# A change to a kernel

A Trainium2 kernel in raw Bass. Each change is traced through the code before it is run; then its result is given, and at the end why.

## The inputs

From the reference program:

~~~python
D_MODEL = 2048
BATCH = 1
SEQ = 256
DEPTH = 1
DEC_BATCH = 8
DEC_SEQ = 4
PAST_LEN = 1024
PAGE_SIZE = 128
HEAD_DIM = 128
A_GROUPS = ((128, 1), (512, 4), (2048, 16))
A_HPG = 2
A_HEADS = A_HPG * len(A_GROUPS)
A_QBLK = 128
B_HEADS = 4
B_BLOCK = 256
B_TOPK = 3
B_QBLK = 128
C_CHUNK = 128
C_GROUPS = 4
C_GROUP_DIM = 128
C_WIDTH = C_GROUPS * C_GROUP_DIM
D_WINDOWS = (2, 4, 8, 16)
D_GROUP_DIM = 128
D_WIDTH = len(D_WINDOWS) * D_GROUP_DIM
D_STATE = max(D_WINDOWS) - 1
D_FF = 5632
CONV_W = 3
REL_BUCKETS = 32
REL_MAX_EXACT = 16
REL_MAX_DIST = 2048
N_BIAS_HEADS = A_HEADS + B_HEADS
N_BRANCH = 4
EPS = 1e-6
NEG = -1e30
A_W = A_HEADS * HEAD_DIM
A_OUT = A_HPG * HEAD_DIM
B_W = B_HEADS * HEAD_DIM
OFF_AQ = 0
OFF_AK = OFF_AQ + A_W
OFF_AV = OFF_AK + A_W
OFF_BQ = OFF_AV + A_W
OFF_BK = OFF_BQ + B_W
OFF_BV = OFF_BK + B_W
OFF_C = OFF_BV + B_W
OFF_D = OFF_C + 2 * C_WIDTH
OFF_G = OFF_D + D_WIDTH
N_IN = OFF_G + N_BRANCH * D_MODEL
~~~

The reference program's inputs, by name, type and shape:

~~~text
x_prompt: float32 [1, 256, 2048]
x_sample: float32 [8, 4, 2048]
cache_win0: float32 [1, 8, 128, 2, 2, 128]
cache_win1: float32 [1, 8, 512, 2, 2, 128]
cache_win2: float32 [1, 8, 1024, 2, 2, 128]
cache_k: float32 [1, 80, 128, 4, 128]
cache_v: float32 [1, 80, 128, 4, 128]
page_table: int32 [8, 8]
state_pool: float32 [1, 8, 15, 512]
state_conv: float32 [1, 8, 2, 11264]
rel_bias_table: float32 [32, 10]
norm_mix_pre: float32 [1, 2048]
w_in: float32 [1, 2048, 13568]
c_ln_g: float32 [1, 512]
c_ws: float32 [1, 4, 128, 128]
c_bs: float32 [1, 4, 128]
d_w: float32 [1, 4, 128, 128]
d_scale: float32 [1, 512]
p_a: float32 [1, 256, 2048]
p_b: float32 [1, 512, 2048]
p_c: float32 [1, 512, 2048]
p_d: float32 [1, 512, 2048]
w_o: float32 [1, 2048, 2048]
norm_mix_post: float32 [1, 2048]
norm_ffn_pre: float32 [1, 2048]
w_up: float32 [1, 2048, 11264]
conv_w: float32 [1, 3, 11264]
conv_b: float32 [1, 11264]
w_down: float32 [1, 5632, 2048]
norm_ffn_post: float32 [1, 2048]
~~~

## The kernel

This version passes the check below. Parts that the changes do not touch are left out, as marked.

~~~python
from contextlib import ExitStack
import numpy as np
import concourse.bass as bass
from concourse import mybir
F32 = mybir.dt.float32
F32R = mybir.dt.float32r
I32 = mybir.dt.int32
ALU = mybir.AluOpType
ACT = mybir.ActivationFunctionType
AX = mybir.AxisListType
P = 128
D_MODEL, KC = 2048, 16
NP_TOK, NB, NT = 256, 8, 4
NS = NB * NT
TOK = NP_TOK + NS
A_HEADS, B_HEADS, HPG = 6, 4, 2
N_HEADS = A_HEADS + B_HEADS
PAST, NPG = 1024, 8
WIN_LEN = (128, 512, 1024)
WINDOW_PIECES = ((2, 0, 4), (1, 0, 2), (2, 1, 4), (0, 0, 1), (2, 2, 4), (1, 1, 2), (2, 3, 4))
BLOCK_KEYS, N_BLOCKS = 256, 4
D_WIN = (2, 4, 8, 16)
HIST = 15
D_FF = 5632
FC = D_FF // P
SCALE = 128.0 ** -0.5
EPS = 1e-6
NEG = -1e30
Q_A, K_A, V_A, Q_B, K_B, V_B, U_C, V_C, X_D, N_MIX = 0, 6, 12, 18, 22, 26, 30, 34, 38, 42
# ... lines 30 to 32 left out
N_O = 14
SEG = 4
UNIT_COLS = 512
N_RAW, N_SPLIT = 4, 2
# ... lines 37 to 41 left out
HW = 2 + NP_TOK + NB * (2 + NT)
# ... lines 43 to 46 left out
        self.sem, self.known, self.key = sem, known, key
        self.n, self.round = 0, None
    def step(self, name, by=1):
        self.n += by
        self.known[self.key, name] = (self.n, self.round)
        return by
# ... lines 53 to 58 left out
    def at(self, name, i=None, back=0):
        n, loop = self.known.get((self.key, name), (1, None))
        if loop is None:
            return n
        per = self.known.get((self.key, "per", loop), 0)
        n -= back * per
        assert n >= 0, (self.key, name)
        return n if i is None else i * per + n
def constants():
# ... lines 68 to 80 left out
    win0 = onehot(131 - i, i >= 3)
# ... lines 82 to 89 left out
    sample = np.concatenate([past, win0, win1, win2, own_causal.reshape(33, -1), own_self.reshape(33, -1)], 1)
    count = np.minimum(np.arange(16) + 1, np.array(D_WIN)[:, None])
    ramp = (np.array(D_WIN)[:, None] / count).astype(np.float32).reshape(1, 64)
# ... lines 93 to 99 stand in the diff
S_SELF = S_CAUSAL + NT * NB * NS
S_ALL = S_SELF + NT * NB * NS
def build(nc, known, d, o, ctx):
# ... lines 103 to 105 left out
    CH = TOK * 4
    R_XN = base
    R_Z = R_XN + 2 * KC * CH
    R_RAW = R_Z + 49152
    R_SPLIT = R_RAW + N_RAW * 8192
    R_M = R_SPLIT + 2 * N_SPLIT * 8192
    R_VTOK = R_M + N_O * CH
    R_U = R_VTOK + 2 * 1280 * 4 + 256
    R_SMALL = R_M + 2 * KC * CH
    assert R_U + 10240 <= R_SMALL
    def sb(name, shape, dt, at):
        return nc.alloc_sbuf_tensor_at(name, shape, dt, offset=at)
    small = [R_SMALL]
    def keep(name, shape, dt=F32):
        n = 4
        for s in shape[1:]:
            n *= s
        at = small[0]
        small[0] += (n + 31) // 32 * 32
        return sb(name, shape, dt, at)
# ... lines 126 to 153 left out
    v_tok = sb("v_tok", [P, 2, 1280], F32, R_VTOK)
    O = sb("O", [P, N_O, TOK], F32, R_M)
    oh_sample = sb("oh_sample", [65, S_ALL], F32, R_RAW)
    oh_r = sb("oh_r", [65, S_ALL], F32R, R_RAW + (S_ALL * 4 + 31) // 32 * 32)
# ... lines 158 to 176 stand in the diff
    acc = sb("acc", [P, 4, TOK], F32, R_Z + 2 * N_O * CH + 4 * CH)
    tmp = sb("tmp", [P, 4, TOK], F32, R_Z + 2 * N_O * CH + 8 * CH)
    M_hi = sb("M_hi", [P, KC, TOK], F32R, R_M)
# ... lines 180 to 193 left out
    sq_f = sb("sq_f", [P, 4, SEG, TOK], F32, R_M)
    ident = keep("ident", [P, P])
    ones = keep("ones", [P, P])
    conv = keep("conv", [P, 4, 2 * FC])
# ... lines 198 to 225 stand in the diff
    if small[0] > nc.sbuf_usable_end:
        raise ValueError(f"SBUF: {small[0]} over {nc.sbuf_usable_end}")
    NORM = {"mix_pre": 0, "mix_post": 16, "ffn_pre": 32, "ffn_post": 48, "c_ln": 64, "d_scale": 68}
    ps = nc.alloc_psum_tensor("ps", [P, 8, 512], F32)
    u_dram = nc.dram_tensor("u_dram", [N_HEADS, P, 384], F32)
    x_dram = nc.dram_tensor("x_dram", [P, KC, TOK], F32)
    def view(t, n_part, off, dims):
        a = t[:]
        return bass.AP(a.tensor, a.offset + off, [[a.ap[0][0], n_part]] + dims)
    pe = Count(sem("pe_done"), known, "pe")
    act = Count(sem("act_done"), known, "act")
    dve = Count(sem("dve_done"), known, "dve")
# ... lines 238 to 244 left out
    kv_landed = [sem(f"kv_landed{s}") for s in range(6)]
    win_landed = [[sem(f"win{w}_{x}_landed") for w in (1, 2, 0)] for x in ("keys", "values")]
# ... lines 247 to 250 left out
    keys_turned, scored = sem("keys_turned"), sem("scored")
    keys_even, keys_odd = sem("keys_even"), sem("keys_odd")
    q_put = sem("q_put")
# ... lines 254 to 262 left out
    def store(e, dst, src):
        n_stored[0] += 16
        e.dma_start(dst, src).then_inc(stored, 16)
# ... lines 266 to 273 left out
    NU = len(units)
# ... lines 275 to 290 left out
        def name(x):
            return ("last", x) if last else x
        def at(count, x, back=0):
            if not last:
                return count.at(x, i, back=back)
            return count.at(x, NB - 2) if back else count.at(("last", x))
        return name, at
    @block.sync
    def _(sp):
# ... lines 300 to 304 left out
        for name, dst, src in (
                ("nrow", nrow[0:16, :], d["norm_mix_pre"][0].rearrange("(c p) -> c p", p=P)),
                ("nrow", nrow[16:32, :], d["norm_mix_post"][0].rearrange("(c p) -> c p", p=P)),
                ("nrow", nrow[32:48, :], d["norm_ffn_pre"][0].rearrange("(c p) -> c p", p=P)),
                ("nrow", nrow[48:64, :], d["norm_ffn_post"][0].rearrange("(c p) -> c p", p=P)),
                ("nrow", nrow[64:68, :], d["c_ln_g"][0].rearrange("(c p) -> c p", p=P)),
# ... lines 311 to 313 left out
        def load(no, src):
            u, _, slot, _ = no
            if not isinstance(u, int) or u >= N_RAW:
                need = u - (N_RAW - 1)
                if not isinstance(need, int):
                    need = sp.snap(sp.to_reg(need))
# ... lines 320 to 330 left out
        for name, dst, src in (
                ("tab2", tab2[0:32, :], d["rel_bias_table"]),
                ("tab2", tab2[32:64, :], d["rel_bias_table"]),
                ("prow", prow[:, 0:3, :], d["conv_w"][0].rearrange("w (c p) -> c w p", p=P)),
                ("prow", prow[:, 3, :], d["conv_b"][0].rearrange("(c p) -> c p", p=P)),
                ("oh_prompt", oh_prompt[:, :, :], d["c_prompt"].rearrange("b (g i) -> b g i", g=4)),
# ... lines 337 to 357 left out
        for m in range(2):
            sp.wait_ge(act.sem, act.at(("k_tok", m)))
            sp.wait_ge(dve.sem, dve.at(("v_tok", m)))
            for g in range(3):
# ... lines 362 to 364 left out
                dst = o[2 + g][0, 0, t0:t0 + P]
# ... lines 366 to 371 left out
        for g in range(3):
            L = WIN_LEN[g] + (NT if g == 2 else 0)
            dst = o[9 + g][0]
# ... lines 375 to 389 left out
        for row, dst, n in ((0, 0, 32), (0, 32, 32), (32, 64, 1)):
            sp.dma_start(oh_sample[dst:dst + n, :], d["c_sample"][row:row + n, :]).then_inc(landed["oh_sample"], 16)
        sp.wait_ge(pe.sem, pe.at(("PV", NU - 1)))
        sp.wait_ge(dve.sem, dve.at(("P", NU - 1)))
        sp.wait_ge(pool.sem, pool.at("z_own"))
# ... lines 395 to 409 left out
        def next_keys(i, half):
            need = i * 8 + (4 * half + 4)
            if not isinstance(i, int):
                need = sp.snap(sp.to_reg(need))
# ... lines 414 to 416 left out
        def sample_loads(i, first, last):
# ... lines 418 to 425 left out
            if not first:
                need = used("pv_b")
                if not last:
                    need = sp.snap(sp.to_reg(need))
# ... lines 430 to 436 left out
        for half in range(2):
# ... lines 438 to 469 left out
        for c in range(7):
            nk = 13 if c < 2 * FC - 84 else 12
            r = c * TAIL
            for t, rows_out in ((0, o[8][0, 0]), (2, o[16][0].rearrange("n t c -> (n t) c"))):
                k = rows_out.shape[0]
                dst = bass.AP(rows_out.tensor, rows_out.offset + c * P, [[2 * D_FF, k], [7 * P, nk], [1, P]])
# ... lines 476 to 486 left out
    def _(e):
# ... lines 488 to 492 left out
        e.wait_ge(pool.sem, pool.at("ident"))
        e.memset(tab[32:33, :], NEG).then_inc(pool.sem, pool.step("tab_neg"))
        e.wait_ge(pool.sem, pool.at("tab_neg"))
# ... lines 496 to 501 stand in the diff
        e.tensor_copy(xe_a[:, :, HIST:XS], Z[:, X_D:N_MIX, 0:NP_TOK]).then_inc(pool.sem, pool.step("xe1"))
        for c in range(4):
            e.tensor_copy(view(xe_a, P, c * XE + XS + HIST, [[HIST + NT, NB], [1, NT]]),
                          view(Z, P, (X_D + c) * TOK + NP_TOK, [[NT, NB], [1, NT]]))\
# ... lines 506 to 520 left out
        e.affine_select(out=ws_T[:, :, :], in_=ws_T[:, :, :], compare_op=ALU.is_ge, fill=0.0, base=0,
                        pattern=[[0, 4], [1, P]], channel_multiplier=-1).then_inc(pool.sem, pool.step("ws_T"))
        e.tensor_copy(z_own[:, :, :], Z[:, 0:30, NP_TOK:TOK]).then_inc(pool.sem, pool.step("z_own"))
# ... lines 524 to 537 stand in the diff
                e.tensor_copy(view(qpad_a, P, 16 * g + 12 * h, [[QA, NB], [1, NT]]), src)\
                    .then_inc(pool.sem, pool.step(("qa", g, h)))
                if g:
                    e.tensor_copy(view(qpad_a, P, 48 + 64 * (g - 1) + 36 * h, [[QA, NB], [9, NT]]), src)\
                        .then_inc(pool.sem, pool.step(("qa9", g, h)))
        e.wait_ge(pool.sem, pool.at(("qa9", 2, 1)))
# ... lines 544 to 550 stand in the diff
        sample_queries(0)
        with e.Fori(1, NB) as i:
            sample_queries(i)
        e.wait_ge(landed["x_back"], 16)
        for q in (0, 2):
            e.wait_ge(dve.sem, dve.at(("mix_post", "w", 4 * q + 3)))
            e.tensor_tensor(x1[:, 4 * q:4 * q + 4, :], x1[:, 4 * q:4 * q + 4, :], m_T[:, 4 * q:4 * q + 4, :],
                            ALU.add).then_inc(pool.sem, pool.step(("x1", q)))
# ... lines 559 to 562 left out
        with e.Fori(0, 11) as i:
# ... lines 564 to 569 left out
            for s in range(2):
                e.wait_ge(h_copied, i * 4 + (2 * s + 2))
                e.tensor_copy(view(tails, P, i * (4 * TAIL) + FC * s * TAIL, [[TAIL, 4], [1, 2]]),
                              H[s][:, :, NP_TOK:HS]).then_inc(tails_put, 1)
# ... lines 574 to 576 left out
        for q in (0, 2):
            e.wait_ge(dve.sem, dve.at(("ffn_post", "w", 4 * q + 3)))
            e.tensor_tensor(m_T[:, 4 * q:4 * q + 4, :], m_T[:, 4 * q:4 * q + 4, :], x1[:, 4 * q:4 * q + 4, :],
                            ALU.add).then_inc(pool.sem, pool.step(("yf", q)))
    @block.scalar
    def _(e):
        def hi(no, k=SEG, n=UNIT_COLS):
# ... lines 584 to 587 left out
            e.activation(w_hi[s][:, 0:k, 0:n], w_raw[slot][:, 0:k, 0:n], ACT.Copy).then_inc(hi_ready, 1)
# ... lines 589 to 665 left out
        e.activation(xd_rows[0:HIST, 0, :], ps[0:HIST, 7, :], ACT.Copy).then_inc(act.sem, act.step("xd_prompt"))
        e.activation(xd_rows[:, 1, :], ps[0:NS, 3, :], ACT.Copy).then_inc(act.sem, act.step("xd_own"))
        e.wait_ge(landed["x_saved"], 16)
        for c in range(4):
            e.wait_ge(pe.sem, pe.at(("dy", c)))
            e.activation(O[:, 10 + c, :], ps[:, (1, 2, 6, 7)[c], 0:TOK], ACT.Identity,
                         scale=gains[:, NORM["d_scale"] + c:NORM["d_scale"] + c + 1])\
                .then_inc(act.sem, act.step(("od", c)))
        def prompt_out(k):
            groups, oc, m = units[k]
            e.wait_ge(pe.sem, pe.at(("PV", k)))
            e.activation(O[:, oc, m * P:m * P + P], ps[:, room(k)[0], 384:512], ACT.Copy)\
                .then_inc(act.sem, act.step(("O", k)))
        def exponentials(k):
# ... lines 680 to 682 left out
            e.activation(view(Lp, P, lp, [[1, n]]), view(Lp, P, lp, [[1, n]]), ACT.Exp, bias=col[:, c:c + 1],
                         accum_out=col[:, 3 + c:4 + c]).then_inc(act.sem, act.step(("E", k)))
        exponentials(0)
        for k, (groups, oc, m) in enumerate(units):
# ... lines 687 to 693 left out
            e.activation(view(PTp, P, lp, [[1, n]]), view(ps, P, at, [[1, n]]), ACT.Copy)\
                .then_inc(act.sem, act.step(("pt", k)))
            if k < NA - 1:
                exponentials(k + 1)
# ... lines 698 to 723 stand in the diff
                .then_inc(act.sem, act.step(name("E_a")))
# ... lines 725 to 738 stand in the diff
            e.activation(oa[:, :], ps[0:8, 6, 0:256], ACT.Identity, scale=col[0:8, 5:6])\
                .then_inc(act.sem, act.step(name("oa")))
# ... lines 741 to 747 left out
        e.wait_ge(pe.sem, pe.at(("last", "ota")))
        e.wait_ge(dve.sem, dve.at(("last", "o_a")))
# ... lines 750 to 754 left out
        with e.Fori(0, 4) as i:
# ... lines 756 to 765 left out
            e.activation(M_hi[:, bass.ds(i * 4, 4), :], acc[:, :, :], ACT.Copy).then_inc(merged_hi, 1)
# ... lines 767 to 869 left out
    def _(e):
# ... lines 871 to 879 left out
        def rstd(tag):
            e.wait_ge(act.sem, act.at((tag, "sd")))
            e.reciprocal(stat[:, 2, :], stat[:, 1, :]).then_inc(dve.sem, dve.step((tag, "rstd")))
# ... lines 883 to 918 left out
            lo(unit_no(0, 8, 0, j))
        e.wait_ge(landed["tab2"], 32)
# ... lines 921 to 934 stand in the diff
            for j in range(8):
                lo(unit_no(4, 8, i, j))
# ... lines 937 to 942 left out
        e.scalar_tensor_tensor(out=vn[:, :, :], in0=view(ps, P, 6 * 512, [[0, 4], [1, TOK]]), scalar=-1.0 / 512,
                               in1=Z[:, V_C:X_D, :], op0=ALU.mult, op1=ALU.add).then_inc(dve.sem, dve.step("xc"))
        e.wait_ge(landed["x_saved"], 16)
        for m in range(3):
            e.wait_ge(pe.sem, pe.at(("tok", 2 * m + 1)))
            n = P if m < 2 else NS
            dst = v_tok[:, m, :] if m < 2 else v_own[:, :]
            e.tensor_copy(dst, view(ps, n, 3 * 512, [[1, 1280]])).then_inc(dve.sem, dve.step(("v_tok", m)))
# ... lines 951 to 959 left out
        e.reciprocal(stat[:, 2, :], stat[:, 1, :]).then_inc(dve.sem, dve.step("c_rstd"))
        e.wait_ge(dve.sem, dve.at("c_rstd"))
        for c in range(4):
            g = NORM["c_ln"] + c
            e.scalar_tensor_tensor(out=vn[:, c, :], in0=vn[:, c, :], scalar=gains[:, g:g + 1], in1=stat[:, 2, :],
                                   op0=ALU.mult, op1=ALU.mult).then_inc(dve.sem, dve.step(("vn", c)))
# ... lines 966 to 984 left out
        for c in range(4):
            e.tensor_tensor(sums[c][:, c, HIST:HIST + 15], sums[c][:, c, HIST:HIST + 15],
                            ramp[:, 16 * c:16 * c + 15], ALU.mult).then_inc(dve.sem, dve.step(("ramp", c)))
        e.wait_ge(dve.sem, dve.at(("ramp", 3)))
        for c in range(4):
# ... lines 990 to 992 left out
            e.scalar_tensor_tensor(out=view(pooled, P, c * TOK + NP_TOK, [[NT, NB], [1, NT]]),
# ... lines 994 to 996 left out
                                   op0=ALU.mult, op1=ALU.subtract).then_inc(dve.sem, dve.step(("pooled", c)))
        def logits(k):
# ... lines 999 to 1002 left out
            e.wait_ge(pe.sem, pe.at(("S", k)))
            if k >= 2:
                e.wait_ge(pe.sem, pe.at(("PT", k - 2 if k < NA else max(NA - 2, k - 3))))
            e.scalar_tensor_tensor(out=view(Lp, P, lp, [[nk, ng], [1, nk]]),
                                   in0=view(ps, P, 512 * bank, [[512, ng], [1, nk]]), scalar=SCALE,
                                   in1=view(U, P, h0 * 256 + 256 - nk, [[512, ng], [1, nk]]),
                                   op0=ALU.mult, op1=ALU.add).then_inc(dve.sem, dve.step(("L", k)))
# ... lines 1010 to 1012 left out
        def normalise(k):
# ... lines 1014 to 1017 left out
            e.reciprocal(col[:, 6 + c:7 + c], col[:, 3 + c:4 + c]).then_inc(dve.sem, dve.step(("rs", k)))
            e.wait_ge(dve.sem, dve.at(("rs", k)))
            e.tensor_scalar(view(Lp, P, lp, [[1, n]]), view(Lp, P, lp, [[1, n]]), col[:, 6 + c:7 + c], None, ALU.mult)\
                .then_inc(dve.sem, dve.step(("P", k)))
        e.wait_ge(landed["u"], 16)
        logits(0)
        for k in range(NU):
            normalise(k)
            for j in range(ahead(k - 1) + 1 if k else 1, ahead(k) + 1):
# ... lines 1027 to 1082 stand in the diff
                                   op0=ALU.mult, op1=ALU.add).then_inc(dve.sem, dve.step(name("L_a0")))
            then(e.scalar_tensor_tensor(out=L_a[:, 320:416], in0=ps[0:8, 6, 320:416], scalar=SCALE,
                                        in1=view(bias_a, 8, i * 96 + 320, [[1, 96]]),
                                        op0=ALU.mult, op1=ALU.add), "L_a")
            e.tensor_reduce(col[0:8, 3:4], L_a[:, :], AX.X, ALU.max, negate=True)\
                .then_inc(dve.sem, dve.step(name("nm_a")))
# ... lines 1089 to 1130 stand in the diff
        with e.Fori(0, NB - 1) as i:
            sample(i, False)
        dve.end(NB - 1)
# ... lines 1134 to 1141 left out
        with e.Fori(0, 4) as i:
            def merge(b):
# ... lines 1144 to 1147 left out
                dst = tmp if b else acc
                e.tensor_tensor(dst[:, :, :], ps[:, 4:8, 0:TOK], sig[:, :, :], ALU.mult).then_inc(p_used, 1)
# ... lines 1150 to 1163 left out
            e.tensor_tensor(M_lo[:, bass.ds(i * 4, 4), :], acc[:, :, :], M_hi[:, bass.ds(i * 4, 4), :].bitcast(F32),
                            ALU.subtract).then_inc(merged_lo, 1)
# ... lines 1166 to 1187 left out
        def conv_pair(i, s, k):
# ... lines 1189 to 1192 left out
            for tap in range(3):
                for c in (k, k + 1):
                    w = [view(conv, P, i * 4 + (FC * s + c + 88 * r), [[1, 1]]) for r in range(4)]
                    src = H[s][:, c, tap:tap + HW - 2]
                    dst = hc[s][:, c, 0:HW - 2]
# ... lines 1198 to 1286 left out
    def _(e):
        def turn(dst, src, n):
            return e.transpose(dst, src, ident[0:n, 0:n])
# ... lines 1290 to 1295 left out
        def unit(no, x_hi, x_lo, k0, side, first, last, k=SEG, n=4):
            u, _, _, s = no
            e.wait_ge(lo_ready, u + 1)
            for r in range(k):
                for c in range(n):
                    dst = ps[:, 4 * side + c, 0:TOK]
# ... lines 1302 to 1400 left out
        for m in range(3):
# ... lines 1402 to 1405 left out
            bias = view(bs, 1, 0, [[1, 512]]) if m < 2 else view(bs_own, 1, 0, [[1, 128]])
# ... lines 1407 to 1417 left out
        def logits(k):
            groups, oc, m = units[k]
            if k >= 2:
                e.wait_ge(act.sem, act.at(("O", k - 2 if k < NA else max(NA - 2, k - 4))))
# ... lines 1422 to 1424 left out
            mm.then_inc(pe.sem, pe.step(("S", k)))
# ... lines 1426 to 1428 left out
        for k, (groups, oc, m) in enumerate(units):
# ... lines 1430 to 1433 left out
            e.wait_ge(dve.sem, dve.at(("P", k)))
# ... lines 1435 to 1444 left out
            mm.then_inc(pe.sem, pe.step(("PV", k)))
        e.wait_ge(pool.sem, pool.at("oh_r"))
        e.wait_ge(dve.sem, dve.at("tabr"))
        e.wait_ge(act.sem, act.at(("O", NU - 1)))
        def head_rows(h0, nh, t=None):
            return view(tabr_t, 65, t * 40 + h0 * 4, [[1, 4 * nh]]) if t is not None \
                else view(tabr_all, 65, h0 * 4, [[1, 4 * nh]])
        def biased(dst, h0, nh, off, n, step):
            for t in range(NT):
# ... lines 1454 to 1524 stand in the diff
            for g in range(3):
                for h in range(2):
                    e.matmul(ps[0:8, 6, 320 + 32 * g:352 + 32 * g], qs_a[:, 16 * g + 8 * h:16 * g + 8 * h + 8],
                             z_own[:, K_A + 2 * g + h, :], start=h == 0, stop=h == 1)
            if not last:
                keys(nxt, 0, 2, at)
            for b in (0, 2):
                e.wait_ge(act.sem, at(act, ("kt_a", b)))
            e.wait_ge(dve.sem, at(dve, ("kt_a", 1)))
# ... lines 1534 to 1543 left out
            e.wait_ge(dve.sem, at(dve, ("kt_a", 3)))
            for h in range(2):
                mm = e.matmul(ps[0:8, 6, 0:128], qs_a[:, 8 * h:8 * h + 8], kt_a[:, 3, h * P:h * P + P],
# ... lines 1547 to 1583 stand in the diff
            e.wait_ge(dve.sem, at(dve, "pt_a"))
            e.matmul(ps[0:8, 6, 0:256], pt_a[:, 0:8], win0[:, 256:512], start=True, stop=False)
            for r in range(4):
                e.matmul(ps[0:8, 6, 0:256], pt_a[:, 8 + 8 * r:16 + 8 * r], kv[2][:, r, 256:512],
# ... lines 1588 to 1591 left out
            for g in range(3):
                mm = e.matmul(ps[0:8, 6, 0:256], pt_a[0:NS, 72 + 8 * g:80 + 8 * g], v_own[:, 256 * g:256 * g + 256],
                              start=False, stop=g == 2)
            mm.then_inc(pe.sem, pe.step(name("pv_a")))
# ... lines 1596 to 1614 stand in the diff
        pe.end(NB - 1)
        sample(NB - 1, True)
# ... lines 1617 to 1713 left out
~~~

## The check

Each version is built for the chip and then run in the instruction-level simulator with its race detector on. The run must end, and the outputs must be finite and agree with the reference within bounds. A version can fail by a data race, a semaphore race, a deadlock, NaN or inf, wrong values, a read of memory that it has not written, or a refusal by the build. The simulator fills memory that was never written with NaN and refuses most reads of bytes that still belong to an earlier tile.

## Change 1, to the kernel above

~~~diff
--- before.py
+++ after.py
@@ -93,7 +93,7 @@
     spread = (np.arange(NS) % NT == np.arange(NT)[:, None]).astype(np.float32)
     same = (np.arange(NS)[:, None] // NT == np.arange(NB)).astype(np.float32)
     return {"c_prompt": prompt.reshape(33, 4 * 384), "c_sample": sample, "c_ramp": ramp,
-            "c_spread": spread, "c_same": same, "c_rank": np.tile(np.arange(1, 5, dtype=np.float32), (16, 1))}
+            "c_spread": spread, "c_same": same, "c_rank": np.tile(np.arange(1, 5, dtype=np.float32), (P, 1))}
 S_PAST, S_W0 = 0, PAST + 3
 S_W1, S_W2 = S_W0 + 131, S_W0 + 259
 S_CAUSAL = S_W2 + 64
@@ -158,19 +158,16 @@
     QA = 176
     qpad_a = sb("qpad_a", [P, NB, QA], F32, R_RAW)
     kv = [sb(f"kv{s}", [P, 4, 512], F32, R_Z + 8192 * s) for s in range(6)]
-    bias_b = sb("bias_b", [16, PAST + NB * NS], F32, R_SPLIT)
+    bias_b = sb("bias_b", [P, PAST + NB * NS], F32, R_SPLIT)
     bias_a = sb("bias_a", [8, 320 + NB * 96], F32, R_SPLIT + 5120)
-    kt_b = sb("kt_b", [P, 2, 512], F32, R_SPLIT + 9472)
-    kt_a = sb("kt_a", [P, 4, 512], F32, R_SPLIT + 13568)
-    L_b = sb("L_b", [16, PAST + NS], F32, R_SPLIT + 21760)
-    L_a = sb("L_a", [8, 416], F32, R_SPLIT + 25984)
-    v_hi = [sb(f"v_hi{s}", [P, 4, 512], F32R, R_VTOK + 8192 * s) for s in range(2)]
-    v_lo = [sb(f"v_lo{s}", [P, 4, 512], F32R, R_Z + 8192 * (4 + s)) for s in range(2)]
-    own_hi = sb("own_hi", [NS, 512], F32R, R_VTOK + 16384)
-    own_lo = sb("own_lo", [NS, 512], F32R, R_VTOK + 18432)
-    pt_a = sb("pt_a", [P, 8 + 32 + 32 + 24], F32, R_SPLIT + 28224)
-    ob = sb("ob", [32, 512], F32, R_SPLIT + 28608)
-    oa = sb("oa", [8, 256], F32, R_SPLIT + 30656)
+    kt_b = sb("kt_b", [P, 2, B_HEADS, 512], F32, R_VTOK)
+    kt_a = sb("kt_a", [P, 4, 512], F32, R_SPLIT + 14080)
+    L_b = sb("L_b", [P, PAST + NS], F32, R_SPLIT + 22272)
+    L_a = sb("L_a", [8, 416], F32, R_SPLIT + 26496)
+    pt_b = sb("pt_b", [P, 9, B_HEADS, 32], F32, R_SPLIT + 9472)
+    pt_a = sb("pt_a", [P, 8 + 32 + 32 + 24], F32, R_SPLIT + 28192)
+    ob = sb("ob", [P, P], F32, R_SPLIT + 28576)
+    oa = sb("oa", [8, 256], F32, R_SPLIT + 29088)
     O_hi = sb("O_hi", [P, N_O, TOK], F32R, R_Z)
     O_lo = sb("O_lo", [P, N_O, TOK], F32R, R_Z + N_O * CH)
     sig = sb("sig", [P, 4, TOK], F32, R_Z + 2 * N_O * CH)
@@ -198,28 +195,27 @@
     gains = keep("gains", [P, 72])
     stat = keep("stat", [P, 3, TOK])
     hist_rows = sb("hist_rows", [120, 512], F32, small[0])
-    qpad_b = keep("qpad_b", [P, NB, 64])
     v_own = keep("v_own", [NS, 1280])
-    pt_b = keep("pt_b", [P, 9, 32], F32R)
     z_own = keep("z_own", [P, 30, NS])
     tab = keep("tab", [33, N_HEADS])
     tab2 = keep("tab2", [65, N_HEADS])
     tab_t = keep("tab_t", [65, NT, N_HEADS, NT])
+    tab_b = keep("tab_b", [65, NT, P])
     tab_all = keep("tab_all", [65, N_HEADS, NT])
     tabr_t = keep("tabr_t", [65, NT, N_HEADS, NT], F32R)
+    tabr_b = keep("tabr_b", [65, NT, P], F32R)
     tabr_all = keep("tabr_all", [65, N_HEADS, NT], F32R)
     pages = keep("pages", [1, NB * NPG], I32)
     ramp = keep("ramp", [P, 64])
     spread = keep("spread", [NT, NS])
     same = keep("same", [NS, NB])
-    ot_lo = keep("ot_lo", [P, B_HEADS, NT])
-    rank = keep("rank", [16, 4])
+    rank = keep("rank", [P, 4])
     bs = keep("bs", [1, 4, P])
     bs_own = keep("bs_own", [1, 4, NB, NT])
     wd = keep("wd", [NS, 4, NB, NT])
     col = keep("col", [P, 16])
     win0 = keep("win0", [P, 512])
-    qs_b = keep("qs_b", [P, 64])
+    qs_b = keep("qs_b", [P, B_HEADS, 32])
     qs_a = keep("qs_a", [P, QA])
     xd_rows = sb("xd_rows", [NS, 2, 512], F32, small[0])
     small[0] += 4096
@@ -496,6 +492,7 @@
         e.memset(tab2[64:65, :], NEG).then_inc(pool.sem, pool.step("tab2_neg"))
         e.wait_ge(pool.sem, pool.at("tab2_neg"))
         e.memset(tab_t[:, :, :, :], 0.0).then_inc(pool.sem, pool.step("tab_t0"))
+        e.memset(tab_b[:, :, :], 0.0).then_inc(pool.sem, pool.step("tab_b0"))
         e.wait_ge(lo_ready, U_MIX)
         e.wait_ge(z_copied, 11)
         e.memset(xe_a[:, :, 0:HIST], 0.0).then_inc(pool.sem, pool.step("xe0"))
@@ -524,14 +521,11 @@
         e.wait_ge(landed["oh_sample"], 48)
         e.tensor_copy(oh_r[:, :], oh_sample[:, :]).then_inc(pool.sem, pool.step("oh_r"))
         e.wait_ge(pool.sem, pool.at("oh_r"))
-        e.memset(qpad_b[:, :, :], 0.0).then_inc(pool.sem, pool.step("qb0"))
+        e.memset(qs_b[:, :, :], 0.0).then_inc(pool.sem, pool.step("qb0"))
         e.memset(qpad_a[:, :, :], 0.0).then_inc(pool.sem, pool.step("qa0"))
         e.memset(pt_a[:, :], 0.0).then_inc(pool.sem, pool.step("pt_a0"))
+        e.memset(pt_b[:, :, :, :], 0.0).then_inc(pool.sem, pool.step("pt_b0"))
         e.wait_ge(pool.sem, pool.at("qa0"))
-        for h in range(B_HEADS):
-            e.tensor_copy(view(qpad_b, P, 20 * h, [[64, NB], [1, NT]]),
-                          z_own[:, Q_B + h, :].rearrange("p (n t) -> p n t", t=NT))\
-                .then_inc(pool.sem, pool.step(("qb", h)))
         for g in range(3):
             for h in range(HPG):
                 src = z_own[:, Q_A + 2 * g + h, :].rearrange("p (n t) -> p n t", t=NT)
@@ -544,7 +538,7 @@
         def sample_queries(i):
             if not isinstance(i, int):
                 e.wait_ge(pe.sem, pe.at("own_b", i, back=1))
-            e.tensor_copy(qs_b[:, :], view(qpad_b, P, i * 64, [[1, 64]])).then_inc(q_put, 1)
+            e.tensor_copy(qs_b[:, :, 0:NT], view(z_own, P, i * NT + Q_B * NS, [[NS, B_HEADS], [1, NT]])).then_inc(q_put, 1)
             if not isinstance(i, int):
                 e.wait_ge(pe.sem, pe.at("s_a", i, back=1))
             e.tensor_copy(qs_a[:, :], view(qpad_a, P, i * QA, [[1, QA]])).then_inc(q_put, 1)
@@ -698,26 +692,21 @@
         prompt_out(NU - 1)
         e.wait_ge(dve.sem, dve.at(("P", NU - 1)))
         e.wait_ge(stored, n_stored[1])
-        e.activation(own_hi[:, :], v_own[:, 768:1280], ACT.Copy).then_inc(act.sem, act.step("own_hi"))
         def even_keys(n8, q):
             e.wait_ge(keys_turned, n8 + (q + 1))
-            e.activation(kt_b[:, 0, :], ps[:, q % 3, :], ACT.Copy).then_inc(keys_even, 1)
+            e.activation(kt_b[:, q // 4, q % 4, :], ps[:, 0, :], ACT.Copy).then_inc(keys_even, 1)
         def sample(i, last):
             name, at = sample_steps(i, last)
             for b in (0, 2):
                 e.wait_ge(pe.sem, at(pe, ("kTa", b)))
-                e.activation(kt_a[:, b, :], ps[:, (8 + b) % 3, :], ACT.Copy)\
+                e.activation(kt_a[:, b, :], ps[:, 0, :], ACT.Copy)\
                     .then_inc(act.sem, act.step(name(("kt_a", b))))
             if not last:
                 even_keys(i * 8 + 8, 0)
-            for half in range(2):
-                e.wait_ge(kv_landed[4 + half], i * 64 + 64)
-                e.activation(v_hi[half][:, :, :], kv[4 + half][:, :, :], ACT.Copy)\
-                    .then_inc(act.sem, act.step(name(("v_hi", half))))
             if not last:
                 even_keys(i * 8 + 8, 2)
             e.wait_ge(dve.sem, at(dve, "nm_b"))
-            e.activation(L_b[:, :], L_b[:, :], ACT.Exp, bias=col[0:16, 0:1], accum_out=col[0:16, 1:2])\
+            e.activation(L_b[:, :], L_b[:, :], ACT.Exp, bias=col[:, 0:1], accum_out=col[:, 1:2])\
                 .then_inc(act.sem, act.step(name("E_b")))
             e.wait_ge(dve.sem, at(dve, "nm_a"))
             e.activation(L_a[:, :], L_a[:, :], ACT.Exp, bias=col[0:8, 3:4], accum_out=col[0:8, 4:5])\
@@ -725,14 +714,13 @@
             if not last:
                 even_keys(i * 8 + 8, 4)
             e.wait_ge(pe.sem, at(pe, "ptb"))
-            e.activation(pt_b[:, 0:8, 0:16], view(ps, P, 7 * 512, [[16, 8], [1, 16]]), ACT.Copy)\
-                .then_inc(act.sem, act.step(name("pt_b0")))
-            e.activation(pt_b[0:NS, 8, 0:16], ps[0:NS, 7, 128:144], ACT.Copy)\
+            e.activation(pt_b[:, 0:4, :, 0:NT], view(ps, P, 7 * 512, [[P, 4], [32, B_HEADS], [1, NT]]), ACT.Copy)\
                 .then_inc(act.sem, act.step(name("pt_b")))
             if not last:
                 even_keys(i * 8 + 8, 6)
             e.wait_ge(pe.sem, at(pe, "pv_b"))
-            e.activation(ob[:, :], ps[0:32, 3, :], ACT.Copy)\
+            e.wait_ge(dve.sem, at(dve, "rs_b"))
+            e.activation(ob[:, :], ps[:, 2, 0:P], ACT.Identity, scale=col[:, 2:3])\
                 .then_inc(act.sem, act.step(name("ob")))
             e.wait_ge(pe.sem, at(pe, "pv_a"))
             e.wait_ge(dve.sem, at(dve, "rs_a"))
@@ -921,14 +909,20 @@
         e.wait_ge(pool.sem, pool.at("tab_t0"))
         e.tensor_copy(view(tab_t, 65, 0, [[4, N_HEADS], [41, NT]]), view(tab2, 65, 0, [[1, N_HEADS], [0, NT]]))\
             .then_inc(dve.sem, dve.step("tab_t"))
+        e.wait_ge(pool.sem, pool.at("tab_b0"))
+        e.tensor_copy(view(tab_b, 65, 0, [[32, B_HEADS], [P + 1, NT]]), view(tab2, 65, A_HEADS, [[1, B_HEADS], [0, NT]]))\
+            .then_inc(dve.sem, dve.step("tab_b"))
         e.tensor_copy(tab_all[:, :, :], view(tab2, 65, 0, [[1, N_HEADS], [0, NT]]))\
             .then_inc(dve.sem, dve.step("tab_all"))
         e.wait_ge(dve.sem, dve.at("tab_all"))
         e.tensor_copy(tabr_t[:, :, :, :], tab_t[:, :, :, :]).then_inc(dve.sem, dve.step("tabr_t0"))
+        e.tensor_copy(tabr_b[:, :, :], tab_b[:, :, :]).then_inc(dve.sem, dve.step("tabr_b0"))
         e.tensor_copy(tabr_all[:, :, :], tab_all[:, :, :]).then_inc(dve.sem, dve.step("tabr_all0"))
         e.wait_ge(dve.sem, dve.at("tabr_all0"))
         e.tensor_tensor(tabr_t[32:64, :, :, :], tab_t[32:64, :, :, :], tabr_t[32:64, :, :, :].bitcast(F32),
                         ALU.subtract).then_inc(dve.sem, dve.step("tabr_t"))
+        e.tensor_tensor(tabr_b[32:64, :, :], tab_b[32:64, :, :], tabr_b[32:64, :, :].bitcast(F32),
+                        ALU.subtract).then_inc(dve.sem, dve.step("tabr_b"))
         e.tensor_tensor(tabr_all[32:64, :, :], tab_all[32:64, :, :], tabr_all[32:64, :, :].bitcast(F32),
                         ALU.subtract).then_inc(dve.sem, dve.step("tabr"))
         with e.Fori(0, 4) as i:
@@ -1027,56 +1021,53 @@
                 logits(j)
         for k in range(2):
             e.wait_ge(pe.sem, pe.at(("bias_b", k)))
-            e.tensor_copy(bias_b[:, 512 * k:512 * k + 512], ps[0:16, k, :]).then_inc(dve.sem, dve.step(("bias_b", k)))
+            e.tensor_copy(bias_b[:, 512 * k:512 * k + 512], ps[:, k, :]).then_inc(dve.sem, dve.step(("bias_b", k)))
         e.wait_ge(pe.sem, pe.at("bias_a"))
         e.tensor_copy(bias_a[:, 0:320], ps[0:8, 2, 0:320]).then_inc(dve.sem, dve.step("bias_past"))
         for g in range(3):
             e.tensor_copy(view(bias_a, 8, 320 + 32 * g, [[96, NB], [1, NS]]),
                           view(ps, 8, (3 * 512, 4 * 512, 4 * 512 + 256)[g], [[NS, NB], [1, NS]]))\
                 .then_inc(dve.sem, dve.step(("bias_own", g)))
-        e.tensor_copy(bias_b[:, PAST:PAST + NB * NS], ps[0:16, 5, 0:NB * NS]).then_inc(dve.sem, dve.step("bias"))
+        e.tensor_copy(bias_b[:, PAST:PAST + NB * NS], ps[:, 5, 0:NB * NS]).then_inc(dve.sem, dve.step("bias"))
         e.wait_ge(dve.sem, dve.at("bias"))
-        e.wait_ge(pool.sem, pool.at("pt_a0"))
-        e.wait_ge(act.sem, act.at("own_hi"))
-        e.tensor_tensor(own_lo[:, :], v_own[:, 768:1280], own_hi[:, :].bitcast(F32), ALU.subtract)\
-            .then_inc(dve.sem, dve.step("own_lo"))
+        e.wait_ge(pool.sem, pool.at("pt_b0"))
         def odd_keys(n8, q):
             e.wait_ge(keys_turned, n8 + (q + 1))
-            e.tensor_copy(kt_b[:, 1, :], ps[:, q % 3, :]).then_inc(keys_odd, 1)
+            e.tensor_copy(kt_b[:, q // 4, q % 4, :], ps[:, 1, :]).then_inc(keys_odd, 1)
         def sample(i, last):
             name, at = sample_steps(i, last)
             def window_keys(b):
                 n = 512 if b == 1 else 256
                 e.wait_ge(pe.sem, at(pe, ("kTa", b)))
-                e.tensor_copy(kt_a[:, b, 0:n], ps[:, (8 + b) % 3, 0:n]).then_inc(dve.sem, dve.step(name(("kt_a", b))))
+                e.tensor_copy(kt_a[:, b, 0:n], ps[:, 1, 0:n]).then_inc(dve.sem, dve.step(name(("kt_a", b))))
             def then(ins, x):
                 ins.then_inc(dve.sem, dve.step(name(x)))
                 e.wait_ge(dve.sem, at(dve, x))
             window_keys(1)
-            e.wait_ge(scored, i * 8 + 8)
+            e.wait_ge(scored, i * 2 + 2)
             e.wait_ge(pe.sem, at(pe, "ptb", back=1))
-            e.tensor_reduce(col[0:16, 6:10], view(ps, 16, 4 * 512, [[BLOCK_KEYS, N_BLOCKS], [1, BLOCK_KEYS]]),
+            e.tensor_reduce(col[:, 6:10], view(ps, P, 4 * 512, [[BLOCK_KEYS, N_BLOCKS], [1, BLOCK_KEYS]]),
                             AX.X, ALU.add).then_inc(dve.sem, dve.step(name("blocks")))
-            e.scalar_tensor_tensor(out=L_b[:, 0:PAST], in0=view(ps, 16, 4 * 512, [[1, PAST]]), scalar=SCALE,
+            e.scalar_tensor_tensor(out=L_b[:, 0:PAST], in0=view(ps, P, 4 * 512, [[1, PAST]]), scalar=SCALE,
                                    in1=bias_b[:, 0:PAST], op0=ALU.mult, op1=ALU.add)\
                 .then_inc(dve.sem, dve.step(name("L_b0")))
             e.wait_ge(pe.sem, at(pe, "own_b"))
-            e.scalar_tensor_tensor(out=L_b[:, PAST:PAST + NS], in0=ps[0:16, 7, 0:NS], scalar=SCALE,
-                                   in1=view(bias_b, 16, i * NS + PAST, [[1, NS]]), op0=ALU.mult, op1=ALU.add)\
+            e.scalar_tensor_tensor(out=L_b[:, PAST:PAST + NS], in0=ps[:, 7, 0:NS], scalar=SCALE,
+                                   in1=view(bias_b, P, i * NS + PAST, [[1, NS]]), op0=ALU.mult, op1=ALU.add)\
                 .then_inc(dve.sem, dve.step(name("L_b")))
             window_keys(3)
             if not last:
                 odd_keys(i * 8 + 8, 1)
             e.wait_ge(dve.sem, at(dve, "L_b"))
-            then(e.tensor_reduce(col[0:16, 10:11], col[0:16, 6:10], AX.X, ALU.min), "least")
-            then(e.scalar_tensor_tensor(out=col[0:16, 12:16], in0=col[0:16, 6:10], scalar=col[0:16, 10:11],
+            then(e.tensor_reduce(col[:, 10:11], col[:, 6:10], AX.X, ALU.min), "least")
+            then(e.scalar_tensor_tensor(out=col[:, 12:16], in0=col[:, 6:10], scalar=col[:, 10:11],
                                         in1=rank[:, :], op0=ALU.is_equal, op1=ALU.mult), "ranks")
-            then(e.tensor_reduce(col[0:16, 11:12], col[0:16, 12:16], AX.X, ALU.max), "last")
-            then(e.tensor_scalar(col[0:16, 12:16], col[0:16, 12:16], col[0:16, 11:12], NEG,
+            then(e.tensor_reduce(col[:, 11:12], col[:, 12:16], AX.X, ALU.max), "last")
+            then(e.tensor_scalar(col[:, 12:16], col[:, 12:16], col[:, 11:12], NEG,
                                  ALU.is_equal, ALU.mult), "drop")
             then(e.tensor_tensor(L_b[:, 0:PAST], L_b[:, 0:PAST],
-                                 view(col, 16, 12, [[1, N_BLOCKS], [0, BLOCK_KEYS]]), ALU.add), "masked")
-            e.tensor_reduce(col[0:16, 0:1], L_b[:, :], AX.X, ALU.max, negate=True)\
+                                 view(col, P, 12, [[1, N_BLOCKS], [0, BLOCK_KEYS]]), ALU.add), "masked")
+            e.tensor_reduce(col[:, 0:1], L_b[:, :], AX.X, ALU.max, negate=True)\
                 .then_inc(dve.sem, dve.step(name("nm_b")))
             e.wait_ge(pe.sem, at(pe, "s_a"))
             e.scalar_tensor_tensor(out=L_a[:, 0:320], in0=ps[0:8, 6, 0:320], scalar=SCALE, in1=bias_a[:, 0:320],
@@ -1089,42 +1080,30 @@
             if not last:
                 odd_keys(i * 8 + 8, 3)
             e.wait_ge(act.sem, at(act, "E_b"))
-            then(e.reciprocal(col[0:16, 2:3], col[0:16, 1:2]), "rs_b")
-            e.tensor_scalar(L_b[:, :], L_b[:, :], col[0:16, 2:3], None, ALU.mult)\
-                .then_inc(dve.sem, dve.step(name("P_b")))
-            def values_lo(half):
-                e.wait_ge(act.sem, at(act, ("v_hi", half)))
-                e.tensor_tensor(v_lo[half][:, :, :], kv[4 + half][:, :, :], v_hi[half][:, :, :].bitcast(F32),
-                                ALU.subtract).then_inc(dve.sem, dve.step(name(("v_lo", half))))
-            values_lo(0)
+            e.reciprocal(col[:, 2:3], col[:, 1:2]).then_inc(dve.sem, dve.step(name("rs_b")))
             if not last:
                 odd_keys(i * 8 + 8, 5)
-            e.wait_ge(act.sem, at(act, "pt_b"))
-            e.tensor_tensor(pt_b[:, 0:8, 16:32], view(ps, P, 7 * 512, [[16, 8], [1, 16]]),
-                            pt_b[:, 0:8, 0:16].bitcast(F32), ALU.subtract).then_inc(dve.sem, dve.step(name("pt_b0")))
-            e.tensor_tensor(pt_b[0:NS, 8, 16:32], ps[0:NS, 7, 128:144], pt_b[0:NS, 8, 0:16].bitcast(F32),
-                            ALU.subtract).then_inc(dve.sem, dve.step(name("pt_b")))
+            e.wait_ge(pe.sem, at(pe, "ptb"))
+            e.tensor_copy(pt_b[:, 4:8, :, 0:NT], view(ps, P, 3 * 512, [[P, 4], [32, B_HEADS], [1, NT]]))\
+                .then_inc(dve.sem, dve.step(name("pt_b0")))
+            e.tensor_copy(pt_b[0:NS, 8, :, 0:NT], view(ps, NS, 2 * 512 + P, [[32, B_HEADS], [1, NT]]))\
+                .then_inc(dve.sem, dve.step(name("pt_b")))
             e.wait_ge(act.sem, at(act, "E_a"))
             e.reciprocal(col[0:8, 5:6], col[0:8, 4:5]).then_inc(dve.sem, dve.step(name("rs_a")))
             if not last:
                 odd_keys(i * 8 + 8, 7)
-            values_lo(1)
             e.wait_ge(pe.sem, at(pe, "pta"))
-            e.tensor_copy(pt_a[:, 0:8], ps[:, 7, 160:168]).then_inc(dve.sem, dve.step(name("pt_a0")))
-            e.tensor_copy(view(pt_a, P, 8, [[4, HPG], [9, NT]]), view(ps, P, 7 * 512 + 168, [[4, HPG], [1, NT]]))\
+            e.tensor_copy(pt_a[:, 0:8], ps[:, 2, 384:392]).then_inc(dve.sem, dve.step(name("pt_a0")))
+            e.tensor_copy(view(pt_a, P, 8, [[4, HPG], [9, NT]]), view(ps, P, 2 * 512 + 392, [[4, HPG], [1, NT]]))\
                 .then_inc(dve.sem, dve.step(name("pt_a1")))
-            e.tensor_copy(view(pt_a, 64, 40, [[4, HPG], [9, NT]]), view(ps, 64, 7 * 512 + 176, [[4, HPG], [1, NT]]))\
+            e.tensor_copy(view(pt_a, 64, 40, [[4, HPG], [9, NT]]), view(ps, 64, 2 * 512 + 400, [[4, HPG], [1, NT]]))\
                 .then_inc(dve.sem, dve.step(name("pt_a2")))
-            e.tensor_copy(pt_a[0:NS, 72:96], ps[0:NS, 7, 184:208]).then_inc(dve.sem, dve.step(name("pt_a")))
+            e.tensor_copy(pt_a[0:NS, 72:96], ps[0:NS, 2, 408:432]).then_inc(dve.sem, dve.step(name("pt_a")))
             e.wait_ge(pe.sem, at(pe, "ota"))
-            e.tensor_copy(ot_lo[:, :], view(ps, P, 7 * 512 + 16, [[36, B_HEADS], [1, NT]]))\
-                .then_inc(dve.sem, dve.step(name("ot_lo")))
-            e.wait_ge(dve.sem, at(dve, "ot_lo"))
-            e.tensor_tensor(view(O, P, i * NT + (2 * TOK + NP_TOK), [[TOK, B_HEADS], [1, NT]]),
-                            view(ps, P, 7 * 512, [[36, B_HEADS], [1, NT]]), ot_lo[:, :], ALU.add)\
-                .then_inc(dve.sem, dve.step(name("o_b")))
+            e.tensor_copy(view(O, P, i * NT + (2 * TOK + NP_TOK), [[TOK, B_HEADS], [1, NT]]),
+                          view(ps, P, 2 * 512 + 256, [[32, B_HEADS], [1, NT]])).then_inc(dve.sem, dve.step(name("o_b")))
             e.tensor_copy(view(O, P, i * NT + NP_TOK, [[TOK, HPG], [1, NT]]),
-                          view(ps, P, 7 * 512 + 128, [[12, HPG], [1, NT]])).then_inc(dve.sem, dve.step(name("o_a")))
+                          view(ps, P, 2 * 512 + 432, [[12, HPG], [1, NT]])).then_inc(dve.sem, dve.step(name("o_a")))
         for q in range(1, 8, 2):
             odd_keys(0, q)
         dve.begin("sample")
@@ -1454,71 +1433,75 @@
                 mm = e.matmul(dst, head_rows(h0, nh, t), oh_r[:, off + step * t:off + step * t + n],
                               start=t == 0, stop=t == NT - 1)
             return mm
+        def biased_b(dst, off, n, step):
+            for t in range(NT):
+                mm = e.matmul(dst, tabr_b[:, t, :], oh_r[:, off + step * t:off + step * t + n],
+                              start=t == 0, stop=t == NT - 1)
+            return mm
         for k in range(2):
-            biased(ps[0:16, k, :], A_HEADS, 4, S_PAST + 3 + 512 * k, 512, -1).then_inc(pe.sem, pe.step(("bias_b", k)))
+            biased_b(ps[:, k, :], S_PAST + 3 + 512 * k, 512, -1).then_inc(pe.sem, pe.step(("bias_b", k)))
         biased(ps[0:8, 2, 0:128], 0, 2, S_W0 + 3, 128, -1)
         e.matmul(ps[0:8, 2, 128:256], head_rows(2, 2), oh_r[:, S_W1:S_W1 + 128], start=True, stop=True)
         e.matmul(ps[0:8, 2, 256:320], head_rows(4, 2), oh_r[:, S_W2:S_W2 + 64], start=True, stop=True)
         biased(ps[0:8, 3, 0:256], 0, 2, S_CAUSAL, 256, 256)
         biased(ps[0:8, 4, 0:256], 2, 2, S_SELF, 256, 256)
         biased(ps[0:8, 4, 256:512], 4, 2, S_SELF, 256, 256)
-        biased(ps[0:16, 5, 0:256], A_HEADS, 4, S_CAUSAL, 256, 256).then_inc(pe.sem, pe.step("bias_a"))
+        biased_b(ps[:, 5, 0:256], S_CAUSAL, 256, 256).then_inc(pe.sem, pe.step("bias_a"))
         e.wait_ge(dve.sem, dve.at("bias"))
         def turn_keys(n, q, at):
             half, h = q // 4, q % 4
             if h == 0:
                 e.wait_ge(kv_landed[half], n * 64 + 64)
-            if q >= 3:
-                e.wait_ge(keys_even if q % 2 else keys_odd, n * 4 + ((q - 3) // 2 + 1))
+            if q >= 2:
+                e.wait_ge(keys_odd if q % 2 else keys_even, n * 4 + q // 2)
             elif at is not None:
-                k = dve if q % 2 == 0 else act
-                e.wait_ge(k.sem, at(k, ("kt_a", q + 1)))
+                k = dve if q % 2 else act
+                e.wait_ge(k.sem, at(k, ("kt_a", q + 2)))
             for pg in range(4):
-                mm = turn(ps[:, q % 3, pg * P:pg * P + P], kv[half][:, pg, h * P:h * P + P], P)
+                mm = turn(ps[:, q % 2, pg * P:pg * P + P], kv[half][:, pg, h * P:h * P + P], P)
             mm.then_inc(keys_turned, 1)
-        def scores(n, q, at):
-            half, h = q // 4, q % 4
-            e.wait_ge(keys_odd if q % 2 else keys_even, n * 4 + (q // 2 + 1))
-            if q == 0:
+        def scores(n, half, at):
+            e.wait_ge(keys_even, n * 4 + (2 * half + 2))
+            e.wait_ge(keys_odd, n * 4 + (2 * half + 2))
+            if half == 0:
                 e.wait_ge(q_put, n * 2 + 1)
                 if at is not None:
                     e.wait_ge(dve.sem, at(dve, "L_b0"))
-            e.matmul(ps[0:16, 4 + half, :], qs_b[:, 16 * h:16 * h + 16], kt_b[:, q % 2, :],
-                     start=h == 0, stop=h == 3).then_inc(scored, 1)
+            for h in range(B_HEADS):
+                mm = e.matmul(ps[32 * h:32 * h + 32, 4 + half, :], qs_b[:, h, :], kt_b[:, half, h, :],
+                              start=True, stop=True)
+            mm.then_inc(scored, 1)
         def keys(n, q0, q1, at):
             for q in range(q0, q1):
                 turn_keys(n, q, at)
-                if q:
-                    scores(n, q - 1, at)
         def sample(i, last):
             name, at = sample_steps(i, last)
             nxt = i + 1
+            def value(x):
+                return x if isinstance(x, int) else e.snap(e.to_reg(x))
             e.wait_ge(win_landed[0][0], i * 16 + 16)
             for h in range(2):
-                if h:
-                    e.wait_ge(keys_even, i * 4 + 4)
-                else:
-                    e.wait_ge(keys_odd, i * 4 + 3)
+                e.wait_ge(keys_odd if h else keys_even, i * 4 + 4)
                 for r in range(4):
-                    mm = turn(ps[:, (8 + h) % 3, r * P:r * P + P], kv[2][:, r, h * P:h * P + P], P)
+                    mm = turn(ps[:, h, r * P:r * P + P], kv[2][:, r, h * P:h * P + P], P)
                 mm.then_inc(pe.sem, pe.step(name(("kTa", h))))
+            need = value(at(act, ("kt_a", 0)))
             e.wait_ge(pool.sem, pool.at("ident"))
             e.wait_ge(win_landed[0][1], i * 16 + 16)
-            e.wait_ge(keys_odd, i * 4 + 4)
+            e.wait_ge(act.sem, need)
             for h in range(2):
                 for r in range(4):
                     c = (4 * h + r) * 64
-                    mm = turn(ps[:, 1, c:c + 64], kv[3][0:64, r, h * P:h * P + P], 64)
+                    mm = turn(ps[:, 0, c:c + 64], kv[3][0:64, r, h * P:h * P + P], 64)
             mm.then_inc(pe.sem, pe.step(name(("kTa", 2))))
             e.wait_ge(win_landed[0][2], i * 16 + 16)
-            e.wait_ge(act.sem, at(act, ("kt_a", 0)))
+            e.wait_ge(dve.sem, at(dve, ("kt_a", 1)))
             for h in range(2):
-                mm = turn(ps[:, 2, h * P:h * P + P], win0[:, h * P:h * P + P], P)
+                mm = turn(ps[:, 1, h * P:h * P + P], win0[:, h * P:h * P + P], P)
             mm.then_inc(pe.sem, pe.step(name(("kTa", 3))))
-            e.wait_ge(dve.sem, at(dve, "o_a", back=1))
-            for h in range(4):
-                mm = e.matmul(ps[0:16, 7, 0:NS], qs_b[:, 16 * h:16 * h + 16], z_own[:, K_B + h, :],
-                              start=h == 0, stop=h == 3)
+            for h in range(B_HEADS):
+                mm = e.matmul(ps[32 * h:32 * h + 32, 7, 0:NS], qs_b[:, h, :], z_own[:, K_B + h, :],
+                              start=True, stop=True)
             mm.then_inc(pe.sem, pe.step(name("own_b")))
             e.wait_ge(q_put, i * 2 + 2)
             e.wait_ge(act.sem, at(act, "oa", back=1))
@@ -1547,37 +1530,39 @@
                               start=h == 0, stop=h == 1)
             mm.then_inc(pe.sem, pe.step(name("s_a")))
             if not last:
-                keys(nxt, 2, 6, at)
-            def value(x):
-                return x if isinstance(x, int) else e.snap(e.to_reg(x))
-            need = value(at(dve, "P_b"))
+                keys(nxt, 2, 5, at)
+                scores(nxt, 0, at)
+                keys(nxt, 5, 6, at)
+            need = value(at(act, "E_b"))
             e.wait_ge(pool.sem, pool.at("ident"))
-            e.wait_ge(dve.sem, need)
+            e.wait_ge(act.sem, need)
             for pg in range(8):
-                turn(ps[:, 7, 16 * pg:16 * pg + 16], L_b[:, pg * P:pg * P + P], 16)
-            turn(ps[0:NS, 7, 128:144], L_b[:, PAST:PAST + NS], 16).then_inc(pe.sem, pe.step(name("ptb")))
+                if pg == 4:
+                    e.wait_ge(dve.sem, at(dve, "o_a", back=1))
+                turn(ps[:, 7 if pg < 4 else 3, pg % 4 * P:pg % 4 * P + P], L_b[:, pg * P:pg * P + P], P)
+            turn(ps[0:NS, 2, P:2 * P], L_b[:, PAST:PAST + NS], P).then_inc(pe.sem, pe.step(name("ptb")))
             if not last:
                 keys(nxt, 6, 8, at)
-            e.wait_ge(dve.sem, at(dve, "pt_b"))
             need = value(at(act, "E_a"))
             e.wait_ge(pool.sem, pool.at("ident"))
             e.wait_ge(act.sem, need)
-            turn(ps[:, 7, 160:168], L_a[:, 0:128], 8)
-            turn(ps[:, 7, 168:176], L_a[:, 128:256], 8)
-            turn(ps[0:64, 7, 176:184], L_a[:, 256:320], 8)
+            turn(ps[:, 2, 384:392], L_a[:, 0:128], 8)
+            turn(ps[:, 2, 392:400], L_a[:, 128:256], 8)
+            turn(ps[0:64, 2, 400:408], L_a[:, 256:320], 8)
             for g in range(3):
-                mm = turn(ps[0:NS, 7, 184 + 8 * g:192 + 8 * g], L_a[:, 320 + 32 * g:352 + 32 * g], 8)
+                mm = turn(ps[0:NS, 2, 408 + 8 * g:416 + 8 * g], L_a[:, 320 + 32 * g:352 + 32 * g], 8)
             mm.then_inc(pe.sem, pe.step(name("pta")))
             e.wait_ge(act.sem, at(act, "ob", back=1))
+            e.wait_ge(act.sem, at(act, "pt_b"))
+            e.wait_ge(dve.sem, at(dve, "pt_b"))
             for pg in range(9):
                 if pg % 4 == 0 and pg < 8:
-                    e.wait_ge(dve.sem, at(dve, ("v_lo", pg // 4)))
-                k = P if pg < 8 else NS
-                hi_v, lo_v = (v_hi[pg // 4][:, pg % 4, :], v_lo[pg // 4][:, pg % 4, :]) if pg < 8 \
-                    else (own_hi[:, :], own_lo[:, :])
-                e.matmul(ps[0:32, 3, :], pt_b[0:k, pg, :], hi_v, start=pg == 0, stop=False, skip_group_check=True)
-                mm = e.matmul(ps[0:16, 3, :], pt_b[0:k, pg, 0:16], lo_v, start=False, stop=pg == 8,
-                              skip_group_check=True)
+                    e.wait_ge(kv_landed[4 + pg // 4], i * 64 + 64)
+                for h in range(B_HEADS):
+                    v = kv[4 + pg // 4][:, pg % 4, h * P:h * P + P] if pg < 8 \
+                        else v_own[:, 768 + h * P:768 + h * P + P]
+                    mm = e.matmul(ps[32 * h:32 * h + 32, 2, 0:P], pt_b[0:P if pg < 8 else NS, pg, h, :], v,
+                                  start=pg == 0, stop=pg == 8, skip_group_check=True)
             mm.then_inc(pe.sem, pe.step(name("pv_b")))
             for w in range(3):
                 e.wait_ge(win_landed[1][w], i * 16 + 16)
@@ -1596,19 +1581,18 @@
             need = value(at(act, "ob"))
             e.wait_ge(pool.sem, pool.at("ident"))
             e.wait_ge(act.sem, need)
-            for h in range(4):
-                mm = turn(ps[:, 7, 32 * h:32 * h + 32], ob[:, h * P:h * P + P], 32)
-            mm.then_inc(pe.sem, pe.step(name("otb")))
+            turn(ps[:, 2, 256:384], ob[:, :], P).then_inc(pe.sem, pe.step(name("otb")))
             if not last:
-                scores(nxt, 7, at)
+                scores(nxt, 1, at)
             need = value(at(act, "oa"))
             e.wait_ge(pool.sem, pool.at("ident"))
             e.wait_ge(act.sem, need)
             for h in range(2):
-                mm = turn(ps[:, 7, 128 + 8 * h:136 + 8 * h], oa[:, h * P:h * P + P], 8)
+                mm = turn(ps[:, 2, 432 + 8 * h:440 + 8 * h], oa[:, h * P:h * P + P], 8)
             mm.then_inc(pe.sem, pe.step(name("ota")))
         keys(0, 0, 8, None)
-        scores(0, 7, None)
+        scores(0, 0, None)
+        scores(0, 1, None)
         pe.begin("sample")
         with e.Fori(0, NB - 1) as i:
             sample(i, False)
~~~

### Trace

1. The diff in order.
- `c_rank` is tiled to P rows and `rank` becomes `[P, 4]`.
- `bias_b`, `L_b` and `ob` grow to 128 partitions. `kt_b` becomes `[P, 2, 4, 512]` at `R_VTOK`. `pt_b` moves from the kept area to `R_SPLIT + 9472` as F32. `v_hi`, `v_lo`, `own_hi`, `own_lo` go, and `kt_a`, `L_a`, `pt_a`, `oa` shift.
- Kept area: `qpad_b`, `ot_lo` and the old `pt_b` go. `tab_b` and `tabr_b` come, and `qs_b` becomes `[P, 4, 32]`.
- Pool: adds memsets of `tab_b`, `qs_b` and `pt_b`, and fills `qs_b` from `z_own`.
- Scalar: drops the high-part value copies. Keys are read from bank 0, `pt_b` from bank 7, and `ob` from bank 2 with scale `col[:, 2:3]`.
- Vector: builds the B table, drops its wait on `own_hi`, reads odd keys from bank 1, `pt_b` from banks 3 and 2, `pt_a` from bank 2, and the outputs from bank 2.
- Tensor: B heads sit on quadrants 0, 32, 64 and 96. `scores` runs per half, and `ptb`, `pta`, `pv_b`, `otb`, `ota` share bank 2 (with 7 and 3 for `ptb`).

2. Does the new R_SPLIT layout overlap itself? `bias_b` is (1024 + 256) * 4 = 5120. `bias_a` is 1088 * 4 = 4352, ending at 9472. `pt_b` is 9 * 4 * 32 * 4 = 4608, ending at 14080. `kt_a` ends at 22272, `L_b` adds 4224 to reach 26496, and `L_a` adds 1664 to reach 28160. `pt_a` spans 28192 to 28576, `ob` ends at 29088 and `oa` at 30112. The region holds 2 * 2 * 8192 = 32768, so this closes. `kt_b` takes 16384 bytes from `R_VTOK`; v_tok plus U reach 10496 + 10240 = 20736, so it stays inside them.

3. Table values. `tab_b` is `[65, 4, 128]`. The destination steps 32 per head and 129 per t, so for table t only column 32h + t is filled. Four accumulating matmuls put head h, token t on row 32h + t; the other rows get zero bias. `tab_b0` is awaited before the copy. In-order increments make `tab_all` cover `tab_b`, and `tabr` cover `tabr_b`. Closed.

4. Scores and finiteness. `qs_b` is memset whole, then columns 0 to 3 of each head are written. Padding rows get score 0, so four equal block sums; `ranks` gives 1 to 4 and drops the last block. The exponent sum stays positive, so `rs_b` is finite. `own_b` gives four quadrants one matmul each, all starting and stopping. Each zero region is a bank and quadrant, so no quadrant clears another. Closed.

5. Key banks. `turn_keys` q >= 2 waits for count `n*4 + q//2` on its own parity: for q = 2, one even copy; for q = 7, three odd copies. That is the previous user of the same bank. `keys(nxt, 0, 2, at)` waits for `kt_a` 2 and 3, the last users of banks 0 and 1. Scores half 0 follow turn 4, and the copies of q 0 to 3 need only turns 0 to 3. Half 1 comes after turn 7. No cycle appears here.

6. Who guards v_tok before Vector writes `kt_b`? SP stores v_tok after `dve.at(("v_tok", m))`. Scalar holds `e.wait_ge(stored, n_stored[1])` before its first key copy. Vector formerly took `act.at("own_hi")`, which inherits that wait; now it takes only `pool.at("pt_b0")`. Its first `odd_keys(0, 1)` needs `keys_turned` at 2, and turns 0 and 1 wait on neither key counter. It writes `kt_b[:, 0, 1, :]`, bytes 2048 to 4095 of v_tok. An order could come through an SP wait before the `oh_sample` or kv loads, and those lines (375 to 389, 395 to 409) are left out. This stays open as a suspected race. Issuing a later DMA on the same queue does not complete an earlier one.

7. The Pool memset of `pt_b`. It follows `landed["oh_sample"]`; SP issues that load before it waits for `("PV", NU - 1)` and `("P", NU - 1)`. So the memset can run during prompt attention. Whether Lp or PTp occupy `R_SPLIT + 9472` stands in left-out lines. Open. Similarly `hist_rows` begins at `small[0]`, which now is where `v_own` begins; formerly `qpad_b` filled those 2048 bytes. Its last reader is left out, so this is open too.

8. Bank 2 at `ptb` and `pta`. Trip i = 0: the last `ptb` transpose writes `ps[0:NS, 2, P:2 * P]`. Vector, after `ptb`, reads bank 3, then `view(ps, NS, 2 * 512 + P, ...)` in bank 2 and steps `pt_b`. Tensor goes on to keys 6 and 7. Key 7 needs `keys_odd` n*4 + 3, which is met by `odd_keys(..., 5)`, placed before the `pt_b` copies. Then it waits only for `E_a` and writes `ps[:, 2, 384:392]`. The old `e.wait_ge(dve.sem, at(dve, "pt_b"))` in front of `pta` has moved behind it. Is anything else ordering Vector's bank 2 read with this write? `E_a` depends on `nm_a`, earlier on Vector. Nothing does. Both touch bank 2, quadrant 0.

9. The next pair in the same bank. After `pta`, Vector reads `ps[:, 2, 384:392]`, 392 to 399, 400 to 407 and 408 to 431, stepping up to `pt_a`. Tensor waits for `ob` back=1, `act pt_b`, `dve pt_b` and the value loads, then runs `e.matmul(ps[32 * h:32 * h + 32, 2, 0:P], ...)`. Vector's `pt_b` step precedes all four `pt_a` copies, so the waits can be met while those copies run. In the old code `pv_b` was in bank 3 and `pta` in bank 7, so they could not meet. Columns are disjoint, but the Trainium skill's PSUM page says a Tensor write and a Vector read in one bank and quadrant collide whatever the columns. In the last sample trip there are no intervening key turns, so nothing separates them either.

10. Remaining bank 2 uses. `ob` is read after `pv_b`, and `otb` waits for `ob`. `pv_a` needs `pt_a` data before it, so `otb` comes after the copies. `o_a` back=1 stands before the pg 4 transpose and therefore before the next bank 2 write. `pv_b` accumulates nine pages with no transpose between, so its bits hold. Values look right if the timing is harmless: unnormalised `L_b` is turned and `ob` is scaled by `col[:, 2:3]` after `rs_b`. Bank 7 reuse by `own_b` follows `act pt_b` of the previous trip.

11. Weighing. No value error, deadlock or illegal operand was found. The Tensor writes into bank 2 against Vector's unfinished reads are unordered in every sample, at `pta` and again at `pv_b`. Steps 6 and 7 add possible races earlier in time, over v_tok, the prompt buffers and `hist_rows`. All are the same kind of fault. The forecast is a data race, most firmly the bank 2 conflict; the main doubt is that its columns are disjoint and a detector going by bytes would let it by.

Verdict before the run: it fails with a data race (chance of passing: 21 in 100).

### Result

The version failed with a data race.

~~~text
RaceCondition: Single-core race (core 0)
WRITE(v_own_132) without proper synchronization with prior op WRITE(hist_rows_131) that updates landed_hist to 16, but this WRITE only waited on landed_hist >= 0. The prior op is SDMA packets on HWDGE queue of Activation (qActDynamicHW) engines 0,1,2,3,4,5,6,7,8,9,10,11,12,13,14 (#13 on engine 0).
Prior Instruction I-2177 : ACT DMACopy out=[dt.float32@hist_rows_131_set:[[512, 120], [1, 512]]] in=[dt.float32@in_state_pool_set:[[512, 120], [1, 512]]] queue=qActDynamicHW mode=Copy oob_is_err=True cce_op=AluOpType.bypass single_packet=False ant_dge_precooked=True  update:S[landed_hist]+=16
Current Instruction I-3140 : DVE TensorCopy wait:S[pe_done]>=39 out=[dt.float32@v_own_132_set:[[1280, 32], [1, 1280]]] in=[dt.float32@ps_set+1536:[[4096, 32], [1, 1280]]]  update:S[dve_done]++1
~~~

## Why change 1 failed

Another version passed the same check. Against the failing version (the hunks that bear on the fault; 3 others are left out):

~~~diff
--- before.py
+++ after.py
@@ -194,7 +194,7 @@
     conv = keep("conv", [P, 4, 2 * FC])
     gains = keep("gains", [P, 72])
     stat = keep("stat", [P, 3, TOK])
-    hist_rows = sb("hist_rows", [120, 512], F32, small[0])
+    hist_rows = keep("hist_rows", [120, 512])
     v_own = keep("v_own", [NS, 1280])
     z_own = keep("z_own", [P, 30, NS])
     tab = keep("tab", [33, N_HEADS])
~~~

`hist_rows = sb("hist_rows", [120, 512], F32, small[0])` takes an address without advancing `small[0]`. Before the change the next allocation was `qpad_b`, 8 * 64 * 4 = 2048 bytes, exactly the 512 * 4 bytes of a `hist_rows` row. Removing `qpad_b` puts `v_own` at that address. The Activation-queue DMA I-2177 fills `hist_rows` from `in_state_pool`. Vector's I-3140, `e.tensor_copy(dst, view(ps, n, 3 * 512, [[1, 1280]]))` with m = 2, writes `v_own` on 32 partitions after waiting only for `pe_done` 39. The message says this write has waited on `landed_hist >= 0`, while the DMA ends at 16. Two writes to partitions 0 to 31 are therefore unordered. The old `qpad_b` memset came later, behind `landed["oh_sample"]`; what ordered it after the load and its reader is not printed.

The repair's `hist_rows = keep("hist_rows", [120, 512])` gives the rows their own 2048 bytes, which is a cure. The rule comes from the message. A chip has the same overlap: the Trainium skill's DMA page says that only the full 16 means the data has landed, so a late load could overwrite `v_own`, or the copy could destroy history rows not yet read. Whether timing on silicon would expose it is not run.

The trace in hindsight. The forecast came out right by a wrong cause: step 11 rested it "most firmly" on the bank 2 conflict. Step 7 named the reported pair's address overlap, `hist_rows` under `v_own`, but left it open; the result settles it. Step 10 says "`o_a` back=1 stands before the pg 4 transpose and therefore before the next bank 2 write"; that holds. Step 7's `pt_b` memset doubt is neither proved nor cleared by the message, and the one printed hunk does not touch it. The message says nothing of the pairs in steps 8 and 9 or of step 6's v_tok doubt. The printed hunk leaves all of them as they are, and 3 hunks of the passing version are not shown, so its pass does not settle them. Steps 6 and 7 rested on left-out lines.

To carry over. When a kept allocation is removed, look for a buffer placed at the bare `small[0]` just before it: check which allocation now lies on those bytes, and whether its first write is ordered after the earlier buffer's load and last read.
